# A change to a kernel

A Trainium2 kernel in raw Bass. Each change is traced through the code before it is run; then its result is given, and at the end why.

## The inputs

From the reference program:

~~~python
D_MODEL = 1024
BATCH = 1
SEQ = 512
DEPTH = 1
RET_HEADS = 4
RET_DK = 256
RET_DV = 512
RET_CHUNK = 128
RET_QK_W = RET_HEADS * RET_DK
RET_V_W = RET_HEADS * RET_DV
ATT_GROUPS = ((128, 1), (512, 4), (2048, 16))
N_ATT_GROUPS = len(ATT_GROUPS)
ATT_HEADS_PER_GROUP = 4
ATT_HEAD_DIM = 128
ATT_GROUP_W = ATT_HEADS_PER_GROUP * ATT_HEAD_DIM
N_ATT_HEADS = N_ATT_GROUPS * ATT_HEADS_PER_GROUP
REL_BUCKETS = 32
REL_MAX_DIST = 2048
D_FF = 4 * D_MODEL
N_BRANCHES = 2
RMS_EPS = 1e-6
GN_EPS = 1e-5
ROPE_BASE = 10000.0
IN_SIZES = ([RET_QK_W, RET_QK_W, RET_V_W, RET_V_W]
            + [ATT_GROUP_W] * (3 * N_ATT_GROUPS)
            + [D_MODEL] * N_BRANCHES)
IN_COLS = sum(IN_SIZES)
IN_OFFSETS = [sum(IN_SIZES[:i + 1]) for i in range(len(IN_SIZES) - 1)]
DEPTH_2 = 2
GRID_W = 64
CTX_LEN = 256
N_GROUPS = 4
GROUP_W = D_MODEL // N_GROUPS
HEAD_DIM = 64
N_HEADS = GROUP_W // HEAD_DIM
NA_WIN_ROWS = 8
NA_WIN_COLS = 16
SGU_CHUNK = 128
DIFF_QK_DIM = HEAD_DIM // 2
def setup_inputs(seed=0):
    out = dict(first_inputs(seed))
    for name, value in second_inputs(seed + 1).items():
        if name != "x":
            out[name + "_2"] = value
    return out
def setup_inputs(seed=0):
    import zlib
    import numpy as np
    out = dict(_drawn_inputs(seed))
    spreads = {}
    factors = {'norm1_g': 5.035,
     'ret_gn_g': 8.0,
     'ret_gn_b': 8.0,
     'norm2_g': 3.656,
     'norm1_g_2': 8.0,
     'norm2_g_2': 4.787,
     'na_rpb_2': 38.24,
     'sgu_ln_g_2': 8.0,
     'sgu_ln_b_2': 8.0,
     'sgu_b_2': 8.0,
     'diff_lq1_2': 8.0,
     'diff_lk1_2': 8.0,
     'diff_lq2_2': 8.0,
     'diff_lk2_2': 8.0,
     'diff_subln_g_2': 64.0,
     'final_g_2': 9.058}
    for name, (base, spread) in spreads.items():
        noise = np.random.default_rng([zlib.crc32(name.encode()), seed]).standard_normal(out[name].shape)
        drawn = base * np.exp(spread * noise) if base else spread * noise
        out[name] = __import__('jax').numpy.asarray(drawn.astype(out[name].dtype))
    for name, factor in factors.items():
        out[name] = (out[name] * factor).astype(out[name].dtype)
    return out
~~~

## The kernel

This version passes the check below. Parts that the changes do not touch are left out, as marked.

~~~python
from contextlib import ExitStack
import concourse.bass as bass
from concourse import mybir
F32 = mybir.dt.float32
F32R = mybir.dt.float32r
ALU = mybir.AluOpType
ACT = mybir.ActivationFunctionType
AX = mybir.AxisListType
P = 128
DM = 1024
KT = DM // P
S = 512
SC = 256
FF = 4 * DM
RET_HEADS, RET_DK, RET_DV = 4, 256, 512
# ... lines 16 to 25 left out
GW = 256
HD = 64
# ... lines 28 to 83 left out
class Item:
    def __init__(self, head, tile, of_ctx, group, pos, size):
        self.head, self.tile, self.ctx, self.group, self.pos, self.size = head, tile, of_ctx, group, pos, size
        self.keys = SC if of_ctx else S + SC
def att_items(l):
    its = [Item(h, t, False, h, t, 4) for h in range(4) for t in range(4)]
    if l == 0:
        its += [Item(h, t, True, 4 + h, t, 2) for h in range(4) for t in range(2)]
    return its, 24 * l, 8 * l
def build(nc, d, out):
# ... lines 94 to 102 left out
    with ctx:
        def at(name, shape, dtype, offset):
            return nc.alloc_sbuf_tensor_at(name, shape, dtype, offset=offset)
        def sem(name):
            return ctx.enter_context(nc.semaphore(name))
# ... lines 108 to 140 left out
        lam = at("lam", [P, 4], F32, o + 5056)
# ... lines 142 to 174 left out
        n_sq = [at(f"n_sq{i}", [P, S], F32, F1 + 65536 + 2048 * i) for i in range(2)]
        n_acc = at("n_acc", [P, S], F32, F1 + 69632)
        n_junk = at("n_junk", [P, DM], F32, F1 + 73728)
        n_junkc = at("n_junkc", [P, DM], F32, F1 + 77824)
        n_sqc = at("n_sqc", [P, KT, SC], F32, F1 + 77824)
        n_diag = at("n_diag", [P, 4, P], F32, F1 + 71680)
        n_t = [at(f"n_t{i}", [P, S], F32, F1 + 73728 + 2048 * i) for i in range(2)]
        aqk = at("aqk", [P, 2, GROUPS, 2, S], F32, F1 + 32768)
        av = at("av", [P, GROUPS, 4, 256], F32, F1 + 57344)
        av_raw = [at(f"av_raw{i}", [P, 4, 256], F32, F1 + 4096 + 8192 * i) for i in range(2)]
        bias = at("bias", [P, 4 * S], F32, F1 + 69632)
        bias_g = [at("bias_g0", [P, 2 * P], F32, F1 + 77824), at("bias_g1", [P, 2 * P], F32, F1 + 81920)]
        sb = [at("sb0", [P, 768], F32, CXO), at("sb1", [P, 768], F32, CXO + 3072)]
        pt = at("pt", [P, 6, P], F32, F1 + 78848)
        m_hi = at("m_hi", [P, KT, S], F32R, F1 + 32768)
        m_lo = at("m_lo", [P, KT, S], F32R, F1 + 49152)
        sgb = at("sgb", [P, KT, S], F32, F1 + 65536)
        F2 = F1 + 16384
        mid_hi = [at(f"mid_hi{i}", [P, 4, S], F32R, F2 + 8192 * i) for i in range(2)]
        mid_lo = [at(f"mid_lo{i}", [P, 4, S], F32R, F2 + 16384 + 8192 * i) for i in range(2)]
        midc_hi = [at(f"midc_hi{i}", [P, 4, SC], F32R, F2 + 32768 + 4096 * i) for i in range(2)]
        midc_lo = [at(f"midc_lo{i}", [P, 4, SC], F32R, F2 + 40960 + 4096 * i) for i in range(2)]
        r_t = [at(f"r_t{i}", [P, S], F32, F2 + 49152 + 2048 * i) for i in range(3)]
        x_out = at("x_out", [P, 4, DM], F32, F2)
        CX = at("CX", [P, KT, SC], F32, CXO)
        c_tok = at("c_tok", [P, 2, DM], F32, F1 + 49152)
        hc_hi = at("hc_hi", [P, KT, SC], F32R, F1)
        hc_lo = at("hc_lo", [P, KT, SC], F32R, F1 + 8192)
        sgu = at("sgu", [P, 6, 512], F32, F2)
        fo = at("fo", [P, 2, S], F32, F2 + 12288)
        foc = at("foc", [P, 2, SC], F32, F2 + 16384)
        y_diff = at("y_diff", [P, 6, GW], F32, F2 + 12288)
        y_fo = at("y_fo", [P, 2, S], F32, F2 + 18432)
        y_foc = at("y_foc", [P, 2, SC], F32, F2 + 22528)
        Q2 = F2 + 24576
        naq, nak, dfq, dfk = (at(nm, [P, 2, S], F32, Q2 + 4096 * i) for i, nm in enumerate(("naq", "nak", "dfq", "dfk")))
        naqc, nakc, dfqc, dfkc = (at(nm, [P, 2, SC], F32, Q2 + 16384 + 2048 * i)
                                  for i, nm in enumerate(("naqc", "nakc", "dfqc", "dfkc")))
        nav = at("nav", [P, 6, GW], F32, Q2 + 24576)
        dfv = at("dfv", [P, 6, GW], F32, Q2 + 30720)
        y_sq = at("y_sq", [P, 4, HD], F32, Q2 + 36864)
        y_ss = at("y_ss", [P, 6, 4], F32, Q2 + 37888)
        y_std = at("y_std", [P, 6, 4], F32, Q2 + 37984)
        ln_st = at("ln_st", [P, 6, 6], F32, Q2 + 38080)
        ln_mv = at("ln_mv", [P, 6, 2], F32, Q2 + 38240)
        ln_std = at("ln_std", [P, 6], F32, Q2 + 38304)
        ln_rstd = at("ln_rstd", [P, 6], F32, Q2 + 38336)
        den = at("den", [P, 2, 4], F32, Q2 + 38368)
# ... lines 223 to 229 stand in the diff
        subln = at("subln", [P, HD], F32, Q2 + 40608)
        na_mask = at("na_mask", [P, GRID], F32, Q2 + 40864)
        dft = at("dft", [P, 2, 4, S], F32, H0)
        u_f = at("u_f", [P, 6, 2, GW], F32, H0 + 16384)
        rope2 = at("rope2", [P, 2, S], F32, H0 + 28672)
        ws = at("ws", [P, 4, P], F32, H0 + 32768)
        wst = at("wst", [P, 4, P], F32, H0 + 34816)
        ln_gb = at("ln_gb", [P, 2, GW], F32, H0 + 36864)
        cc = at("cc", [P, 2 * P], F32, H0 + 39424)
        rotm = at("rotm", [P, P], F32, H0 + 40448)
        rot_t = [at(f"rot_t{i}", [P, S], F32, H0 + 40960 + 2048 * i) for i in range(2)]
        dfk_hi = at("dfk_hi", [P, 2, S], F32R, H0 + 43008)
        sbb = [at("sbb0", [P, 768], F32, H0 + 25600), at("sbb1", [P, 768], F32, Q2 + 41120)]
        na_bias = at("na_bias", [P, 4, NB_DR - 1, GRID], F32, H0 + 28672)
        qz_hi = [at(f"qz_hi{i}", [P, 2, S], F32R, H0 + 4096 * i) for i in range(2)]
        qz_lo = [at(f"qz_lo{i}", [P, 2, S], F32R, H0 + 8192 + 4096 * i) for i in range(2)]
        nak_hi = at("nak_hi", [P, 2, S], F32R, Q2 + 8192)
        nakc_hi = at("nakc_hi", [P, 2, SC], F32R, Q2 + 20480)
        nak_lo = at("nak_lo", [P, 2, S], F32R, Q2 + 4096)
        nakc_lo = at("nakc_lo", [P, 2, SC], F32R, Q2 + 18432)
        sba = [at(f"sba{i}", [P, 768], F32, H0 + 16384 + 3072 * i) for i in range(2)]
        pt2 = at("pt2", [P, 6, P], F32, H0 + 22528)
        dfq_hi = at("dfq_hi", [P, 2, S], F32R, F1 + 85152)
        dfqc_hi = at("dfqc_hi", [P, 2, SC], F32R, F1 + 89248)
        dfq_lo = at("dfq_lo", [P, 2, S], F32R, Q2 + 8192)
        dfqc_lo = at("dfqc_lo", [P, 2, SC], F32R, Q2 + 20480)
        qs = at("qs", [P, 8, S], F32R, 8320)
        ks = at("ks", [P, 8, S + SC], F32R, 8320 + 16384)
        qcs = at("qcs", [P, 8, SC], F32R, 8320 + 40960)
        PS = ctx.enter_context(nc.psum_tensor("psum", [P, 8, 512], F32))
        G = [PS[:, i, :] for i in range(4)]
        X0, X1, C0, C1 = (PS[:, i, :] for i in range(4, 8))
        X01 = PS[:, 4:6, :].rearrange("p b n -> p (b n)")[:, 0:768]
        SPAIR = [PS[:, 2 * i:2 * i + 2, :].rearrange("p b n -> p (b n)")[:, 0:768] for i in range(2)]
        S3 = [PS[:, 3 * i:3 * i + 3, :].rearrange("p b n -> p (b n)") for i in range(2)]
        T2 = PS[:, 6:8, :].rearrange("p b n -> p (b n)")[:, 0:768]
        O2 = PS[:, 7, 256:512]
        CB = [C0, C1]
        def result_bank(par, j):
            return CB[par] if j == 2 else G[2 * par + j]
        const_in = sem("const_in")
        vrow_in, vrow3_in = sem("vrow1_in"), sem("vrow3_in")
        x_in = sem("x_in")
        rel_in = sem("rel_in")
        w_in = [sem("w_in0"), sem("w_in1")]
        hi_done, lo_done = sem("w_hi_done"), sem("w_lo_done")
        gemm_done, psum_free = sem("gemm_done"), sem("psum_free")
        vec_t = sem("vec_transposed")
        csil_ready, mod_ready = sem("csil_ready"), sem("mod_ready")
        ada0_in = [sem(f"ada0_in{i}") for i in range(4)]
        ada0_sum, ada0_done = sem("ada0_sum"), sem("ada0_done")
        ada_in = [sem("ada_in0"), sem("ada_in1")]
        ada_sum, ada_mm, ada_evac = sem("ada_sum"), sem("ada_mm"), sem("ada_evac")
        av_out, av_in = [sem("av_out0"), sem("av_out1")], [sem("av_in0"), sem("av_in1")]
        xt_done, xt_read = sem("xt_done"), sem("xt_read")
        rel_ready, u_done, u_read, bias_g_in = (sem(s) for s in ("rel_ready", "u_done", "u_read", "bias_g_in"))
        bias_in = [sem(f"bias_in{r}") for r in range(4)]
        u_out = [sem("u_out0"), sem("u_out1")]
        sq_ready, sq_used, sq_added, ms_ready, std_ready, diag_ready, rstd_ready, nf_ready, nhi_done, hs_ready = (
            sem(s) for s in ("sq_ready", "sq_used", "sq_added", "ms_ready", "std_ready", "diag_ready", "rstd_ready", "nf_ready", "nhi_done", "hs_ready"))
        x_ready, eps_ready = sem("x_ready"), sem("eps_ready")
        csq_ready, csq_used, x_scaled = sem("ctx_squares_ready"), sem("ctx_squares_used"), sem("x_scaled")
        rope_in, decay_in = sem("rope_in"), sem("decay_in")
        roped, s_done, s_masked, pv_done, o_evac, v_centred, gsq_done, var_done, gstd_done, zf_done, zhi_done, zlo_done = (
            sem(s) for s in ("roped", "ret_s_done", "ret_s_masked", "ret_pv_done", "ret_o_evac", "v_centred",
                             "gsq_done", "var_done", "gn_std_done", "z_f32_done", "z_hi_done", "z_lo_done"))
        acc_free = sem("acc_free")
        merged_a = sem("merged_a")
        sc_done, mx_done, exp_done, p_ready, t_done, pt_ready, apv_done, att_hi_done, att_lo_done = (
            sem(s) for s in ("att_scores", "att_max", "att_exp", "att_p", "att_pt_psum", "att_pt",
                             "att_pv", "att_hi", "att_lo"))
        mf_done, mhi_done, mlo_done = sem("merge_f32"), sem("merge_hi"), sem("merge_lo")
        relu_done, midhi_done, midlo_done = sem("relu_done"), sem("mid_hi_done"), sem("mid_lo_done")
        yt_done, yt_evac, out_done = sem("out_transposed"), sem("out_evac"), sem("out_done")
        v3_t, v2_t, v3_done = sem("vec3_transposed"), sem("vec2_transposed"), sem("vec3_done")
        vrow2_in, lam_in, lam_dot, lam_exp = (sem(n_) for n_ in ("vrow2_in", "lam_in", "lam_dot", "lam_exp"))
        rpb_in, nb_out = [sem("rpb_in0"), sem("rpb_in1")], [sem("nb_out0"), sem("nb_out1")]
        ctx_in, ct_done, ct_read = sem("ctx_in"), sem("ct_done"), sem("ct_read")
        cc_in, rope2_in, ws_in, dft_in, ln_in, bb_in = (
            sem(n_) for n_ in ("cc_in", "rope2_in", "ws_in", "dft_in", "ln_in", "bb_in"))
        f1_done, u_evac, rot_done, rot_read, ws_done, wst_ready, f2_done, f2_read = (
# ... lines 311 to 319 stand in the diff
            sem(n_) for n_ in ("na_s", "na_max", "na_exp", "na_t", "na_pt", "na_pv", "na_out"))
        ytp_done, y_hi, y_lo = sem("y_transposed"), sem("y_hi"), sem("y_lo")
        stacked, stacked_c = [sem("stacked0"), sem("stacked1")], sem("stacked_ctx")
        nb_dram = nc.dram_tensor("nb_scratch", [2, 4, GRID, NB_ROW], F32, kind="Internal").ap()
        wada2 = d["ada_w_2"].rearrange("l (k p) n -> l p k n", p=P)
        win2 = d["w_in_2"].rearrange("l (k p) n -> l p k n", p=P)
        wout2 = d["w_out_2"].rearrange("l (k p) n -> l p k n", p=P)
        wf12 = d["w_ff1_2"].rearrange("l (k p) n -> l p k n", p=P)
        wf22 = d["w_ff2_2"].rearrange("l (k p) n -> l p k n", p=P)
        av_dram = nc.dram_tensor("av_scratch", [2, S, 256], F32, kind="Internal").ap()
        u_dram = nc.dram_tensor("u_scratch", [ATT_HEADS, P, UCOLS], F32, kind="Internal").ap()
        win = d["w_in"].rearrange("l (k p) n -> p (l k) n", p=P)
        wro = d["w_ret_out"].rearrange("l (k p) n -> p (l k) n", p=P)
        wao = d["w_att_out"].rearrange("l (k p) n -> p (l k) n", p=P)
        wo = d["w_o"].rearrange("l (k p) n -> p (l k) n", p=P)
        wf1 = d["w_ff1"].rearrange("l (k p) n -> p (l k) n", p=P)
        wf2 = d["w_ff2"].rearrange("l (k p) n -> p (l k) n", p=P)
        wada = d["w_ada"].rearrange("l (k p) n -> p (l k) n", p=P)
        block = ctx.enter_context(nc.Block())
        def feed(sp, load, w1, w2, n0, between=None):
            def first(b, n, p0):
                for j in range(2):
                    load(n + j, (p0 + j) % 2, w1[:, :, bass.ds(512 * b + 256 * j, 256)])
            def second(b, n, p0):
                for j in range(4):
                    load(n + j, (p0 + j) % 2, w2[:, bass.ds(4 * b, 4), 256 * j:256 * j + 256], 4)
            first(0, n0, n0)
            if between is not None:
                between()
            with sp.Fori(0, 3) as i:
                for q in range(2):
                    n = n0 + 2 + 12 * i + 6 * q
                    first(2 * i + q + 1, n, n0)
                    second(2 * i + q, n + 2, n0)
            first(7, n0 + 38, n0)
            second(6, n0 + 40, n0)
            second(7, n0 + 44, n0)
        @block.sync
        def _(sp):
            def load(n, par, src, kt=KT):
                if not (isinstance(n, int) and n < 2):
                    sp.wait_ge(lo_done, n - 1)
                sp.dma_start(raw[par][:, 0:kt], src).then_inc(w_in[par], 16)
            def cols(w, c, k0=0, kt=KT):
                return w[:, k0:k0 + kt, bass.ds(c, 256)]
            sp.dma_start(x_tok[:], d["x"].rearrange("b (t p) n -> p (b t) n", p=P)).then_inc(x_in, 16)
            sp.dma_start(ident[:], d["ident"]).then_inc(const_in, 16)
            for name, (r0, rows) in V1.items():
# ... lines 368 to 375 left out
            for j, name in enumerate(("diff_lq1_2", "diff_lk1_2", "diff_lq2_2", "diff_lk2_2")):
# ... lines 377 to 432 left out
            for l in range(2):
# ... lines 434 to 441 left out
                for half in range(2):
                    sp.dma_start(dft[:, half], d["dft"][half].rearrange("(t p) n -> p t n", p=P)).then_inc(dft_in, 16)
                for half, name in enumerate(("sgu_ln_g_2", "sgu_ln_b_2")):
                    sp.dma_start(ln_gb[:, half], bass.AP(d[name].tensor, l * GW, [[0, P], [1, GW]])).then_inc(ln_in, 16)
                sp.dma_start(subln[:], bass.AP(d["diff_subln_g_2"].tensor, l * HD, [[0, P], [1, HD]])).then_inc(ln_in, 16)
                sp.dma_start(na_mask[:], d["na_mask"]).then_inc(ln_in, 16)
                def stack(dst, c0, w, src, quads, a, half, landed):
                    r0, t0 = 64 * a + 32 * half, 2 * a + half
# ... lines 450 to 452 left out
                sp.wait_ge(df_split, 4 * l + 3)
                for a in range(2):
                    for half in range(2):
                        stack(ks, 0, S, dfk_hi, (0, 1), a, half, stacked[a])
                        stack(ks, 0, S, dfk_lo, (2, 3), a, half, stacked[a])
                        stack(qs, 0, S, dfq_hi, (0, 2), a, half, stacked[a])
                        stack(qs, 0, S, dfq_lo, (1, 3), a, half, stacked[a])
                        stack(ks, S, SC, dfkc_hi, (0, 1), a, half, stacked[a])
                        stack(ks, S, SC, dfkc_lo, (2, 3), a, half, stacked[a])
                if l == 0:
                    sp.wait_ge(df_split, 4)
                    for a in range(2):
                        for half in range(2):
                            stack(qcs, 0, SC, dfqc_hi, (0, 2), a, half, stacked_c)
                            stack(qcs, 0, SC, dfqc_lo, (1, 3), a, half, stacked_c)
# ... lines 468 to 477 left out
                sp.wait_ge(df_s, 24 if l == 0 else 40)
# ... lines 479 to 481 left out
            for i in range(8):
                sp.wait_ge(yt_evac, i + 1)
                c_ = slice(512 * (i // 4), 512 * (i // 4) + 512)
                sp.dma_start(out.rearrange("b (t p) n -> p (b t) n", p=P)[:, i % 4, c_],
                             x_out[:, i % 4, c_]).then_inc(out_done, 16)
            sp.wait_ge(out_done, 128)
        @block.tensor
        def _(pe):
# ... lines 490 to 582 left out
            def twin_sums(ks):
                s = norm_count[0]
                for k in ks:
                    pe.wait_ge(sq_ready, 8 * s + k + 1)
                    for t in range(4):
                        c_ = 16 * t + 2 * k
                        mm = pe.matmul(X1[:, c_:c_ + 2], n_sq[k % 2][:, t * P:(t + 1) * P], g_sq[:, k, :], start=True, stop=True)
# ... lines 590 to 613 left out
            for i, a in enumerate((0, 1, 2, 3, 4, 5, 6, 7, 12, 13, 8, 9, 10, 11)):
# ... lines 615 to 625 left out
            def ada_turn(g, par, vecs=1, bank_=C1):
                pe.wait_ge(ada_sum, 4 * g + 4)
# ... lines 628 to 638 left out
            def ret_head(h, n, with_out, first=False):
# ... lines 640 to 657 left out
                for jb, (dst, c0) in enumerate(((X0, 0), (X1, 0), (C0, 0), (C0, 256))):
# ... lines 659 to 682 left out
            def bias_table(head):
# ... lines 684 to 691 left out
                for c, dst in enumerate((X0, X1)):
# ... lines 693 to 816 left out
            def attention(l, kind, sems, score, values, free, last_copied):
                done_t, pt_ok, p_ok, pv, outs = sems
                its, i0, g0 = att_items(l)
                score(0, its[0])
                score(1, its[1])
                for i in range(len(its) + 1):
                    if i + 2 < len(its):
                        score(i + 2, its[i + 2])
                    if i:
                        it = its[i - 1]
                        pe.wait_ge(pt_ok, i0 + i)
                        nt = it.keys // P
                        if it.pos == 0 and nt <= 4:
                            free(it)
                        for t in range(nt):
                            mm = pe.matmul(O2[:, it.pos * HD:(it.pos + 1) * HD], pt2[:, t, :],
                                           values[:, t + 6 - nt, it.head * HD:(it.head + 1) * HD], start=t == 0, stop=t == nt - 1)
                        mm.then_inc(pv, 1)
                    if i < len(its):
# ... lines 836 to 839 left out
                        for t in range(it.keys // P):
                            if t == 4 and it.pos == 0:
# ... lines 842 to 844 left out
            for l in range(2):
# ... lines 846 to 894 left out
                for c in range(2):
                    pe.wait_ge(rot_read, 4 * l + c + 1)
                    for t in range(4):
                        for half in range(2):
                            mm = pe.matmul((X0, X1)[c][:], u_f[:, t, c, half * P:(half + 1) * P], dft[:, half, t, :],
                                           start=t + half == 0, stop=t == 3 and half == 1)
                    mm.then_inc(f2_done, 1)
                if wc:
                    pe.wait_ge(rot_read, 3)
                    for c in range(2):
                        for t in range(2):
                            for half in range(2):
                                mm = pe.matmul(C0[:, 256 * c:256 * c + 256], u_f[:, 4 + t, c, half * P:(half + 1) * P],
                                               dft[:, half, t, 0:S:2], start=t + half == 0, stop=t == 1 and half == 1)
# ... lines 909 to 911 left out
                for t in range(T):
                    for g in range(4):
                        c_ = (t % 2) * GW + g * HD
                        mm = pe.matmul(G[1 + t // 2][:, c_:c_ + HD], wst[:, g, :], sgu[:, t, GW + g * HD:GW + (g + 1) * HD],
# ... lines 916 to 920 left out
                i0, g0 = att_items(l)[1:]
                def df_score(i, it):
                    tok = slice(it.tile * P, (it.tile + 1) * P)
                    if it.pos == 0:
# ... lines 925 to 928 left out
                    if i >= 2:
                        pe.wait_ge(df_e2, i0 + i - 1)
                    for half in range(2):
                        t_ = 2 * it.head + half
                        q_ = (qcs if it.ctx else qs)[:, t_, tok]
                        for a_, b_ in ([(S, S + SC)] if it.ctx else [(0, SC), (SC, S + SC)] if half else [(0, S), (S, S + SC)]):
                            c_ = 768 * half + a_ - (S if it.ctx else 0)
                            mm = pe.matmul(S3[i % 2][:, c_:c_ + b_ - a_], q_, ks[:, t_, a_:b_], start=True, stop=True)
                    mm.then_inc(df_s, 1)
                its = att_items(l)[0]
                groups = its[-1].group + 1
                def df_free(it):
                    if l:
                        pe.wait_ge(na_out, g0)
                    if g0 + it.group:
                        pe.wait_ge(df_out, g0 + it.group)
                def na_free(it):
                    pe.wait_ge(df_out, g0 + groups)
                    if g0 + it.group:
                        pe.wait_ge(na_out, g0 + it.group)
                attention(l, "diff", (df_t, df_pt, df_comb, df_pv, df_out), df_score, dfv, df_free, lambda: None)
                def na_score(i, it):
# ... lines 951 to 953 left out
                    if it.pos == 0:
                        pe.wait_ge(nqz_ready, g0 + it.group + 1)
                    if i < 2:
                        pe.wait_ge(df_e2, i0 + len(its) - 1 + i)
# ... lines 958 to 965 left out
                attention(l, "na", (na_t, na_pt, na_exp, na_pv, na_out), na_score, nav, na_free,
                          lambda: pe.wait_ge(df_pt, i0 + len(its)))
                pe.wait_ge(na_out, att_items(l)[2] + its[-1].group + 1)
                j = 0
                y0 = 16 * l
                for st in range(2 if wc else 1):
                    for c in range(2, 8):
                        if c == 6 and st == 0:
                            pe.wait_ge(yd_ready, l + 1)
# ... lines 975 to 1009 left out
            for half in range(2):
                pe.wait_ge(x_ready, 4 * half + 4)
                for t in range(4):
                    i = 4 * half + t
                    if i >= 2:
                        pe.wait_ge(yt_evac, i - 1)
                    for k in range(4):
                        mm = pe.transpose(G[i % 2][:, k * P:(k + 1) * P], X[:, 4 * half + k, t * P:(t + 1) * P], ident[:])
                    mm.then_inc(yt_done, 1)
        @block.scalar
        def _(act):
# ... lines 1021 to 1154 left out
            act.activation(lam[:, 0:4], lam[:, 0:4], ACT.Exp).then_inc(lam_exp, 1)
# ... lines 1156 to 1158 left out
            for j in range(4):
# ... lines 1160 to 1165 left out
                for c, src in enumerate((X0, X1, C0)):
# ... lines 1167 to 1331 left out
            for l in range(2):
# ... lines 1333 to 1341 left out
                for u in range(9):
# ... lines 1343 to 1348 left out
                    for i, r_ in enumerate((2, 0, 1) if n + u == C_FIRST else range(WITH_CTX[n + u])):
# ... lines 1350 to 1368 left out
                for j, (whole, part) in enumerate(((dfq, dfq_hi), (dfk, dfk_hi), (dfkc, dfkc_hi), (dfqc, dfqc_hi))[0:4 if wc else 3]):
                    if j < 2:
                        act.wait_ge(rot_read, 4 * l + 2 * j + 2)
                    act.copy(part[:], whole[:]).then_inc(df_hi, 1)
# ... lines 1373 to 1378 left out
                its, i0, g0 = att_items(l)
                N_ = len(its)
                first_of = [it for it in its if it.pos == 0]
                def take_pt(i, it, done_t, pt_ok, pv):
# ... lines 1383 to 1385 left out
                    nt = it.keys // P
                    act.copy(pt2[:, 0:nt, :], T2[:, 0:it.keys].rearrange("p (t n) -> p t n", t=nt)).then_inc(pt_ok, 1)
                def df_exps(i, it):
                    act.wait_ge(df_mx, i0 + i + 1)
                    if i >= 2:
                        act.wait_ge(df_t, i0 + i - 1)
                    if it.pos == 0 and it.group > 1:
                        act.wait_ge(df_out, g0 + it.group - 1)
                    for half, (dst, done) in enumerate(((sba[i % 2], df_e1), (sbb[i % 2], df_e2))):
                        act.activation(dst[:, 0:it.keys], S3[i % 2][:, 768 * half:768 * half + it.keys], ACT.Exp,
                                       bias=dneg[:, i % 2, half:half + 1],
                                       accum_out=dden[:, it.group % 2, half, it.pos:it.pos + 1]).then_inc(done, 1)
# ... lines 1398 to 1402 left out
                for i in range(N_):
# ... lines 1404 to 1412 left out
                    take_pt(i, its[i], df_t, df_pt, df_pv)
                for it in first_of[1:4]:
                    nqz_his(it)
                def na_exps(i, it):
# ... lines 1417 to 1419 left out
                    if it.pos == 0 and it.group > 1:
                        act.wait_ge(na_out, g0 + it.group - 1)
                    act.activation(sba[i % 2][:, 0:it.keys], S3[i % 2][:, 0:it.keys], ACT.Exp, bias=stat2[:, i % 2:i % 2 + 1],
                                   accum_out=den[:, it.group % 2, it.pos:it.pos + 1]).then_inc(na_exp, 1)
                na_exps(0, its[0])
                for i in range(N_):
                    if i + 1 < N_:
                        na_exps(i + 1, its[i + 1])
                    if its[i].pos == its[i].size - 1 and its[i].group + 4 < len(first_of):
                        nqz_his(first_of[its[i].group + 4])
# ... lines 1430 to 1432 left out
                act.wait_ge(ss_ready, l + 1)
                act.activation(y_std[:, 0:T, :], y_ss[:, 0:T, :], ACT.Sqrt, bias=eps_t[:, 0:1],
                               scale=1.0 / HD).then_inc(ystd_ready, 1)
                act.wait_ge(na_out, g0 + its[-1].group + 1)
# ... lines 1437 to 1470 left out
        def _(dve):
# ... lines 1472 to 1498 left out
            def one_over_root(out, tiles=4):
# ... lines 1500 to 1502 left out
                dve.reciprocal(out, n_std[:, c % 2, 0:tiles])
# ... lines 1504 to 1576 left out
            def lam_and_sums():
# ... lines 1578 to 1580 left out
                dve.tensor_reduce(lam[:, 0:4], ldot[:].rearrange("p a b c -> p (a b) c"), AX.X, ALU.add).then_inc(lam_dot, 1)
                dve.wait_ge(v3_done, 2)
                dve.wait_ge(lam_exp, 1)
                for l in range(2):
                    dve.tensor_scalar(lam[:, l:l + 1], lam[:, l:l + 1], lam[:, 2 + l:3 + l], LAM_INIT[l], ALU.subtract, ALU.add)
                dve.drain()
                dve.tensor_scalar(lam[:, 0:2], lam[:, 0:2], -1.0, None, ALU.mult)
                dve.memset(accr[:], 0.0)
            def ada_slot(s, i=None, two=True):
                par, kp = s % 2, s % 4
                acc = ada_acc[s // 4 % 2]
                if kp:
                    dve.drain()
                dve.wait_ge(ada_in[par], 16 * (s // 2 + 1) if i is None else 64 * i + 16 * (s // 2 + 1))
                for kk in range(2):
                    k = 2 * kp + kk
                    if kk:
                        dve.drain()
                    for v in range(2 if two else 1):
                        c_ = csil2[:, v, k:k + 1] if two else csil[:, k:k + 1]
                        if k == 0:
                            last = dve.tensor_scalar(acc[:, v, :], ada_raw[par][:, kk, :], c_, None, ALU.mult)
                        else:
                            last = dve.scalar_tensor_tensor(out=acc[:, v, :], in0=ada_raw[par][:, kk, :], scalar=c_,
                                                            in1=acc[:, v, :], op0=ALU.mult, op1=ALU.add)
                last.then_inc(ada_sum, 1)
# ... lines 1607 to 1627 left out
            def z_f32(h):
                dve.wait_ge(gstd_done, h + 1)
                dve.reciprocal(gn_rstd[:], gn_std[:])
# ... lines 1631 to 1668 left out
            def ret_head(h, n, with_out):
# ... lines 1670 to 1697 left out
                for jb, (src, c0) in enumerate(((X0, 0), (X1, 0), (C0, 0), (C0, 256))):
# ... lines 1699 to 1748 left out
            def att_norm(i):
                dve.wait_ge(exp_done, i + 1)
                dve.reciprocal(stat[:, i % 2, 2:3], stat[:, i % 2, 1:2])
# ... lines 1752 to 1891 left out
            for l in range(2):
# ... lines 1893 to 1923 left out
                    dve.bn_stats(ln_st[:, t, :], sgu[:, t, GW:2 * GW])
                dve.drain()
                for t in range(T):
                    last = dve.bn_aggr(ln_mv[:, t, :], ln_st[:, t, :])
                last.then_inc(mv_ready, 1)
                if wc:
                    ada_take2(23, 1)
                dve.wait_ge(psum_free, R(n + 9))
                dve.wait_ge(rope2_in, 16 * (l + 1))
                for j in range(4):
                    src = (dfq, dfk)[j // 2][:, j % 2, :]
                    dve.wait_ge(rot_done, 4 * l + j + 1)
                    if j >= 2:
                        dve.drain()
                    dve.tensor_tensor(rot_t[j % 2][:], (X0, X1, C0, C1)[j][:], rope2[:, 1, :], ALU.mult)
                    dve.tensor_tensor(src, src, rope2[:, 0, :], ALU.mult)
                    dve.drain()
                    dve.tensor_tensor(src, src, rot_t[j % 2][:], ALU.add).then_inc(rot_read, 1)
                for j, (whole, lo_, hi_) in enumerate(((dfq, dfq_lo, dfq_hi), (dfk, dfk_lo, dfk_hi), (dfkc, dfkc_lo, dfkc_hi),
                                                       (dfqc, dfqc_lo, dfqc_hi))[0:4 if wc else 3]):
                    dve.wait_ge(df_hi, 4 * l + j + 1)
                    dve.tensor_tensor(lo_[:], whole[:], hi_[:].bitcast(F32), ALU.subtract).then_inc(df_split, 1)
                dve.wait_ge(lnstd_ready, l + 1)
                dve.wait_ge(ln_in, 64 * (l + 1))
                dve.reciprocal(ln_rstd[:, 0:T], ln_std[:, 0:T])
                dve.tensor_scalar(subln[:], subln[:], 1.0 - LAM_INIT[l], None, ALU.mult)
                dve.drain()
                for t in range(T):
                    dve.tensor_scalar(sgu[:, t, GW:], sgu[:, t, GW:], ln_mv[:, t, 0:1], ln_rstd[:, t:t + 1],
                                      ALU.subtract, ALU.mult)
                dve.drain()
                v_ = sgu[:, 0:T, GW:]
                dve.tensor_tensor(v_, v_, bc(ln_gb[:, 0, :], T), ALU.mult)
                dve.drain()
                dve.tensor_tensor(v_, v_, bc(ln_gb[:, 1, :], T), ALU.add).then_inc(vn_ready, 1)
                for tt in range(T // 2):
                    dve.wait_ge(sg_done, 3 * l + tt + 1)
                    for g in range(4):
                        u_ = sgu[:, 2 * tt:2 * tt + 2, g * HD:(g + 1) * HD]
                        src = G[1 + tt][:].rearrange("p (t n) -> p t n", t=2)[:, :, g * HD:(g + 1) * HD]
                        last = dve.scalar_tensor_tensor(out=u_, in0=src, scalar=vec3[:, 24 + 4 * l + g:25 + 4 * l + g], in1=u_,
                                                        op0=ALU.add, op1=ALU.mult)
                    last.then_inc(sg_out, 1)
                its, i0, g0 = att_items(l)
                N_ = len(its)
                first_of = [it for it in its if it.pos == 0]
                def df_max(i, it):
                    dve.wait_ge(df_s, i0 + i + 1)
# ... lines 1972 to 1985 stand in the diff
                def take(it, exps, sums, pv, dst, outs):
                    r_ = rden[:, it.group % 2, 0:it.size]
                    dve.wait_ge(exps, i0 + items_before(it))
                    dve.reciprocal(r_, sums[:, 0:it.size])
                    dve.drain()
                    dve.wait_ge(pv, i0 + items_before(it))
                    dve.tensor_tensor(dst, O2[:, 0:it.size * HD].rearrange("p (t n) -> p t n", t=it.size),
                                      bass.AP(r_.tensor, r_.offset, [*r_.ap, [0, HD]]), ALU.mult).then_inc(outs, 1)
                def df_dst(it):
                    t0 = 4 if it.ctx else 0
                    return y_diff[:, t0:t0 + it.size, it.head * HD:(it.head + 1) * HD]
                def df_take(it):
                    take(it, df_e1, dden[:, it.group % 2, 0, :], df_pv, df_dst(it), df_out)
                def df_squares(it):
                    t0 = 4 if it.ctx else 0
                    dst = df_dst(it)
                    dve.tensor_tensor(y_sq[:, 0:it.size, :], dst, dst, ALU.mult)
                    dve.drain()
                    return dve.tensor_reduce(y_ss[:, t0:t0 + it.size, it.head], y_sq[:, 0:it.size, :], AX.X, ALU.add)
                for z in (*qz_hi, *qz_lo):
                    dve.memset(z[:].bitcast(F32), 0.0).then_inc(qz_zero, 1)
                df_max(0, its[0])
                df_max(1, its[1])
                for i in range(N_):
                    df_mix(i, its[i])
                    if i + 2 < N_:
                        df_max(i + 2, its[i + 2])
                    if i and its[i - 1].pos == its[i - 1].size - 1:
                        df_take(its[i - 1])
                def mask_bias(h):
                    dve.tensor_tensor(na_bias[:, h], na_bias[:, h], bc(na_mask[:], NB_DR - 1), ALU.add)
                    dve.drain()
                def na_max(i, it):
                    dve.wait_ge(na_s, i0 + i + 1)
                    if not it.ctx:
                        r0 = 6 - 2 * it.tile
                        dve.tensor_tensor(S3[i % 2][:, 0:S], S3[i % 2][:, 0:S],
                                          na_bias[:, it.head, r0:r0 + 8, :].rearrange("p r c -> p (r c)"), ALU.add)
                        dve.drain()
                    dve.tensor_reduce(stat2[:, i % 2:i % 2 + 1], S3[i % 2][:, 0:it.keys], AX.X, ALU.max,
                                      negate=True).then_inc(na_mx, 1)
                def na_take(it):
                    t0 = 4 if it.ctx else 0
                    take(it, na_exp, den[:, it.group % 2, :], na_pv,
                         sgu[:, t0:t0 + it.size, GW + it.head * HD:GW + (it.head + 1) * HD], na_out)
                def nqz_los(it):
                    dve.wait_ge(nqzhi_done, g0 + it.group + 1)
                    r_ = slice(HD * (it.head % 2), HD * (it.head % 2 + 1))
# ... lines 2034 to 2047 left out
                for i in range(N_):
                    if i < 3:
                        nqz_los(first_of[i + 1])
                    if 3 <= i < 3 + len(first_of):
                        last = df_squares(first_of[i - 3])
                        if i - 3 == len(first_of) - 1:
                            last.then_inc(ss_ready, 1)
                            dve.tensor_tensor(yv, yv, bc(subln[:], 4 * T), ALU.mult)
                    if i and its[i - 1].pos == its[i - 1].size - 1:
                        na_take(its[i - 1])
                    if i + 2 < N_:
                        if its[i + 2].pos == 0 and not its[i + 2].ctx:
# ... lines 2060 to 2062 left out
                    if its[i].pos == its[i].size - 1 and its[i].group + 4 < len(first_of):
                        nqz_los(first_of[its[i].group + 4])
                    if i == 6:
                        lo(n + 9, (n + 9) % 2)
                dve.wait_ge(ystd_ready, l + 1)
                dve.reciprocal(y_ss[:, 0:T, :], y_std[:, 0:T, :])
                dve.drain()
                rv_ = y_ss[:, 0:T, :].rearrange("p t h -> p (t h)")
                dve.tensor_tensor(yv, yv, bass.AP(rv_.tensor, rv_.offset, [*rv_.ap, [0, HD]]), ALU.mult).then_inc(yd_ready, 1)
# ... lines 2072 to 2098 left out
                    norm_diag()
                norm_apply(X, scale2[:, 1, 0, :], mod2[l][:, 0, 24:32], hj)
                hj += 1
                if wc:
                    ctx_diag(G[2 * (n % 2)])
                lo(n + 14, (n + 14) % 2)
                if wc:
                    norm_apply(CX, scale2[:, 1, 1, :], mod2[l][:, 1, 24:32], hj, hc_hi, hc_lo, SC, G[2 * (n % 2)])
                    hj += 1
                feed_forward(n + 13, FU[f"end_{l}"], l + 1, nr, 32 + 48 * l,
                             [mod2[l][:, v, 40:48] for v in range(2)], "_0" if wc else None)
            final_norm(vec3[:, 16:24])
        @block.gpsimd
        def _(pool):
            def load_ada(w, c, kp, par):
                pool.dma_start(ada_raw[par][:], w[:, 2 * kp:2 * kp + 2, bass.ds(c, 512)]).then_inc(ada_in[par], 16)
            def loads(w, c0, s0, groups):
                with pool.Fori(0, groups) as i:
                    for kp in range(4):
                        pool.wait_ge(ada_sum, s0 + 4 * i + kp - 1)
                        load_ada(w, c0 + 512 * i, kp, kp % 2)
            for kp in range(2):
                load_ada(wada, 2048, kp, kp)
            for kp in range(2, 4):
                pool.wait_ge(ada_sum, kp - 1)
                load_ada(wada, 2048, kp, kp % 2)
            loads(wada, 2560, 4, 7)
            loads(wada2[0], 0, 32, 6)
            def nb_load(i):
                if i >= 2:
                    pool.wait_ge(nb_out[i % 2], 16 * (i // 2))
                src = bass.AP(d["na_rpb_2"].tensor, i * NB_DR * (2 * NA_COLS - 1),
                              [[0, GRID], [2 * NA_COLS - 1, NB_DR], [1, 2 * NA_COLS - 1]])
                pool.dma_start(rpb[i % 2][:, :, GRID - NA_COLS:GRID + NA_COLS - 1], src).then_inc(rpb_in[i % 2], 16)
            def nb_store(i):
                pool.wait_ge(rpb_in[i % 2], 16 * (i // 2 + 1))
                pool.dma_start(nb_dram[i // 4, i % 4], rpb[i % 2][:].rearrange("p r w -> p (r w)")).then_inc(nb_out[i % 2], 16)
            for s in range(56, 80):
                pool.wait_ge(ada_sum, s - 1)
                load_ada(wada2[0], 512 * ((s - 32) // 4), s % 4, s % 2)
                if s == 57:
                    pool.wait_ge(hs_ready, 16)
                    for buffer in rpb:
                        pool.memset(buffer[:], 0.0)
                    pool.drain()
                    nb_load(0)
                elif 58 <= s < 66:
                    i = s - 58
# ... lines 2147 to 2153 stand in the diff
    c = {"ident": np.eye(P, dtype=f)}
    half = RET_DK // 2
    inv = (np.float64(10000.0) ** (-np.arange(half, dtype=np.float64) / half)).astype(f)
    ang = (np.arange(S, dtype=f)[None, :] * inv[:, None]).astype(np.float64)
    c["rope1"] = np.stack([np.cos(ang), np.sin(ang)], axis=1).astype(f)
    log_g = np.log1p(-(2.0 ** (-5.0 - np.arange(RET_HEADS))))
    rel = np.arange(S)[None, :] - np.arange(P)[:, None]
    c["decay"] = np.stack([np.where(rel >= 0, np.exp(lg * np.maximum(rel, 0)), 0.0) for lg in log_g]).astype(f) * f(RET_DK ** -0.5)
    oh = np.zeros((33, UCOLS), f)
    def bucket(dist):
        big = 16 + (np.log(f(max(dist, 1)) / f(16)) / f(np.log(2048 / 16)) * f(16)).astype(np.int32)
        return dist if dist < 16 else min(int(big), 31)
    for col in range(1024):
        dist = 511 - col
        if 0 <= dist <= 128:
            oh[bucket(dist), col] = 1
        else:
            oh[32, col] = NEG
    for g, dil, every in ((0, 4, 1), (1, 4, 4)):
        for col in range(256):
            m = 127 - col
            if m >= 0 and m % every == 0:
                oh[bucket(m * dil), 1024 + 256 * g + col] = 1
            else:
                oh[32, 1024 + 256 * g + col] = NEG
    c["onehot"] = oh
    k = np.arange(S, dtype=np.int64)
    ang = 2 * np.pi * ((k[:, None] * k[None, :]) % S) / S
    c["dft"] = (np.stack([np.cos(ang), -np.sin(ang)]) / np.sqrt(S * HD)).astype(f)
    k = np.arange(HD)
    ang = 2 * np.pi * ((k[:, None] * k[None, :]) % HD) / HD
    c["cc"] = np.concatenate([np.kron(np.eye(2), np.cos(ang)), np.kron(np.eye(2), np.sin(ang))], axis=1).astype(f)
    nf = DIFF_D // 4
    inv = (np.float64(10000.0) ** (-np.arange(nf, dtype=np.float64) / nf)).astype(f)
    t = np.arange(S)
    by_axis = [(t // GRID).astype(f), (t % GRID).astype(f)]
    ang = np.stack([by_axis[(p % DIFF_D) // (2 * nf)] * inv[p % nf] for p in range(P)]).astype(np.float64)
    c["rope2"] = np.stack([np.cos(ang), np.sin(ang)], axis=1).astype(f)
    rot = np.zeros((P, P), f)
    for m in range(P):
        if (m % (2 * nf)) < nf:
            rot[m + nf, m] = -1
        else:
            rot[m - nf, m] = 1
    c["rotm"] = rot
    col = np.arange(GRID)
    start = np.clip(col - NA_COLS // 2, 0, GRID - NA_COLS)
# ... lines 2201 to 2221 left out
~~~

## The check

Each version is built for the chip and then run in the instruction-level simulator with its race detector on. The run must end, and the outputs must be finite and agree with the reference within bounds. A version can fail by a data race, a semaphore race, a deadlock, NaN or inf, wrong values, a read of memory that it has not written, or a refusal by the build. The simulator fills memory that was never written with NaN and refuses most reads of bytes that still belong to an earlier tile. The race detector takes semaphore waits and drains, with what follows from them, as order. Queue order serves between TensorE's matmuls and transposes, except in the row-tile case below; on another engine it does not order a compute instruction's write after an earlier compute instruction's read, whatever the distance. It also counts as data races, when nothing orders them, two engines on one PSUM bank and 32-partition quadrant, reads included; two matmuls from different row tiles of one tiling mode into one bank and quadrant; and two Pool instructions in which different Q7 cores both read or both write the same 16 partitions, the cores being counted from each operand's start partition. A wait on an engine's compute instruction covers its earlier compute instructions. Most reads of SBUF or PSUM bytes last written under another tensor's name are refused, padding included.

## Change 1, to the kernel above

~~~diff
--- before.py
+++ after.py
@@ -223,7 +223,8 @@
         rden = at("rden", [P, 2, 4], F32, Q2 + 38400)
         dden = at("dden", [P, 2, 2, 4], F32, Q2 + 38432)
         dneg = at("dneg", [P, 2, 2], F32, Q2 + 38496)
-        drec = at("drec", [P, 2], F32, Q2 + 38528)
+        drec = at("drec", [P, 2, 2], F32, Q2 + 38528)
+        minus = at("minus", [P, 1], F32, Q2 + 38560)
         dfk_lo = at("dfk_lo", [P, 2, S], F32R, Q2 + 12288)
         dfkc_lo = at("dfkc_lo", [P, 2, SC], F32R, Q2 + 22528)
         dfkc_hi = at("dfkc_hi", [P, 2, SC], F32R, Q2 + 38560)
@@ -311,9 +312,9 @@
             sem(n_) for n_ in ("f1_done", "u_evac", "rot_done", "rot_read", "ws_done", "wst_ready", "f2_done", "f2_read"))
         mv_ready, lnstd_ready, vn_ready, sg_done, sg_out = (
             sem(n_) for n_ in ("ln_stats", "ln_std_ready", "v_normed", "sgu_mm", "sgu_out"))
-        (df_s, df_split, df_mx, df_e1, df_e2, df_comb, df_t, df_pt, df_pv, df_out, ss_ready, ystd_ready, yd_ready, df_hi,
+        (df_s, df_split, df_coef, df_mx, df_e1, df_e2, df_comb, df_t, df_pt, df_pv, df_out, ss_ready, ystd_ready, yd_ready, df_hi,
          nqz_ready, qz_zero, nqzhi_done, nk_hi, nk_split) = (
-            sem(n_) for n_ in ("df_s1", "df_split", "df_max", "df_e1", "df_e2", "df_comb", "df_t", "df_pt", "df_pv", "df_out",
+            sem(n_) for n_ in ("df_s1", "df_split", "df_coefficient", "df_max", "df_e1", "df_e2", "df_comb", "df_t", "df_pt", "df_pv", "df_out",
                                "df_squares", "df_std", "df_normed", "df_hi", "nqz_ready", "qz_zero",
                                "nqz_hi_done", "nk_hi", "nk_split"))
         na_s, na_mx, na_exp, na_t, na_pt, na_pv, na_out = (
@@ -1972,14 +1973,9 @@
                     both = S3[i % 2].rearrange("p (h n) -> p h n", h=2)[:, :, 0:it.keys]
                     dve.tensor_reduce(dneg[:, i % 2, :], both, AX.X, ALU.max, negate=True).then_inc(df_mx, 1)
                 def df_mix(i, it):
-                    dve.wait_ge(df_e2, i0 + i + 1)
-                    d1, d2 = (dden[:, it.group % 2, half, it.pos:it.pos + 1] for half in range(2))
-                    dve.reciprocal(drec[:, 0:1], d2)
-                    dve.drain()
-                    dve.tensor_scalar(drec[:, 1:2], drec[:, 0:1], d1, lam[:, l:l + 1], ALU.mult, ALU.mult)
-                    dve.drain()
+                    dve.wait_ge(df_coef, i0 + i + 1)
                     p1 = sba[i % 2][:, 0:it.keys]
-                    dve.scalar_tensor_tensor(out=p1, in0=sbb[i % 2][:, 0:it.keys], scalar=drec[:, 1:2], in1=p1,
+                    dve.scalar_tensor_tensor(out=p1, in0=sbb[i % 2][:, 0:it.keys], scalar=drec[:, i % 2, 1:2], in1=p1,
                                              op0=ALU.mult, op1=ALU.add).then_inc(df_comb, 1)
                 def items_before(it):
                     return sum(x.size for x in its if x.pos == 0 and x.group <= it.group)
@@ -2147,7 +2143,31 @@
                     if i < 7:
                         nb_load(i + 1)
                     nb_store(i)
-            loads(wada2[1], 0, 80, 12)
+            loads(wada2[1], 0, 80, 4)
+            for kp in range(2):
+                pool.wait_ge(ada_sum, 96 + kp - 1)
+                load_ada(wada2[1], 2048, kp, kp)
+            def coefficients(l):
+                its, i0 = att_items(l)[0:2]
+                pool.wait_ge(df_mx, i0 + 1)
+                pool.memset(minus[:], -1.0)
+                for i, it in enumerate(its):
+                    d1, d2 = (dden[:, it.group % 2, half, it.pos:it.pos + 1] for half in range(2))
+                    r_, c_ = drec[:, i % 2, 0:1], drec[:, i % 2, 1:2]
+                    pool.wait_ge(df_e2, i0 + i + 1)
+                    if i == 0:
+                        pool.drain()
+                    pool.tensor_tensor(r_, d2, minus[:], ALU.pow)
+                    pool.drain()
+                    pool.tensor_tensor(c_, r_, d1, ALU.mult)
+                    pool.drain()
+                    pool.tensor_tensor(c_, c_, lam[:, l:l + 1], ALU.mult).then_inc(df_coef, 1)
+            coefficients(0)
+            for kp in range(2, 4):
+                pool.wait_ge(ada_sum, 96 + kp - 1)
+                load_ada(wada2[1], 2048, kp, kp % 2)
+            loads(wada2[1], 2560, 100, 7)
+            coefficients(1)
 def constants():
     import numpy as np
     f = np.float32
~~~

### Trace

1. The hunks in order.
   - Allocation: `drec` grows from [P,2] to [P,2,2] at Q2+38528, and `minus` [P,1] F32 is new at Q2+38560.
   - Semaphores: `df_coef` is added to the tuple of names, in the same place on both sides.
   - DVE `df_mix`: the wait on `df_e2`, the reciprocal, the two drains and the product go. A wait on `df_coef` comes, and the scalar becomes `drec[:, i % 2, 1:2]`.
   - Pool: `loads(wada2[1], 0, 80, 12)` is cut into pieces, with `coefficients(0)` and `coefficients(1)` between and after. These read `dden`, `minus` and `lam`, and write `drec`.

2. Ada slot counts. Before: 12 groups of 4 from slot 80, so slots 80 to 127.
   - After: 4 groups give 80..95, then kp 0 and 1 are 96 and 97, then 98 and 99, then `loads(..., 2560, 100, 7)` gives 100..127.
   - Columns: group 4 starts at 512*4 = 2048 and group 5 at 2560.
   - Waits: slot s waits `ada_sum >= s-1`. Slot 97 waits 96, and 98 waits 97.
   - The parity is kp % 2, equal to s % 2. The count agrees.

3. Can Pool and DVE wait on each other for ever? Pool enters `coefficients(0)` once `ada_sum` reaches 96.
   - DVE has `ada_take2(23, 1)` before the layer 0 rotation. Group 23 would end at slot 95 by the numbering of `4 * g + 4`, which gives 96.
   - Slots 96 and 97 are then prefetched. Slots 98 and up come only after the 24 coefficients.
   - No printed line of the layer 0 attention takes a slot. The bodies of the take functions are left out. No cycle shows on the printed lines.

4. `drec` reuse. Pool writes `drec[:, i % 2]` for item i after `df_e2 >= i0+i+1`. The previous reader of that slot is `df_mix(i-2)`.
   - ACT issues the exps of item i after `df_t >= i0+i-1`, the transpose of item i-2. PE passes `df_comb` for that item first, as `attention` takes it for `p_ok`.
   - For i=2 that is `df_t >= 1` and `df_comb` 1; for i=23, `df_t >= 22`. The DVE read is over by then.
   - In bytes, `drec` now covers 38528..38543, clear of `dneg`, which ends at 38512.

5. Does `df_mix` lose the order of its probabilities? `df_coef >= i0+i+1` comes from Pool's last multiply, which follows Pool's `df_e2 >= i0+i+1`. ACT issues `df_e1` before `df_e2` for the same item, so both `sba` and `sbb` are covered.
   - Totals: 24 increments in layer 0; in layer 1, i0 = 24 and 16 more. They match the waits, with Pool the only incrementer.

6. Pool's chain. The memset of `minus`, then the drain at i == 0, then pow reads `minus`.
   - A drain separates pow from the product and the product from the in-place multiply by `lam`.
   - The next item's pow goes to the other slot. Every operand is SBUF over partitions 0 to 127, so each Q7 core keeps its own 16.
   - The Trainium skill (GPSIMD Engine Reference) warns that consecutive Pool instructions are no barrier between cores; no cross-core read occurs here.
   - The skill does not say whether pow is accepted on Pool.
   - Values: d2^-1 * d1 * lam, the same product as before, and `lam` already carries its minus sign.

7. `lam` and `dden`. DVE wrote `lam` long before the reduce that increments `df_mx`, and Pool waits `df_mx` before the loop. `dden` comes from ACT and is covered by `df_e2`. When ACT reuses the group slot it waits `df_out` of group-1, meaning two groups back finished, and `df_out` follows that group's `df_mix`, hence Pool's reads. This closes.

8. The bytes of `minus`. `minus` covers Q2+38560..38563. `dfkc_hi = at("dfkc_hi", [P, 2, SC], F32R, Q2 + 38560)` covers 38560..40607. So `minus` is the first word of `dfkc_hi`, chunk 0, key column 0, on all 128 partitions.
   - Who still reads that word when the memset runs?
   - Readers of `dfkc_hi`: the DVE subtract into `dfkc_lo`, which increments `df_split`, and the SP copies `stack(ks, S, SC, dfkc_hi, (0, 1), a, half, stacked[a])` for a = 0 and 1.
   - The subtract is on DVE before the `df_mx` reduce, so it is ordered.

9. The SP copies against the memset. The memset waits only `df_mx >= i0+1`, which follows `df_s >= i0+1`, the scores of item 0: head 0, tile 0.
   - Those scores read `ks[:, t_, ...]` with t_ = 0 and 1.
   - In `stack`, `r0, t0 = 64 * a + 32 * half, 2 * a + half`. So a = 0 reads partitions 0..63 and fills the slices beginning at 0 and 1. a = 1 reads partitions 64..127 and fills those beginning at 2 and 3, which head 1 reads.
   - The two halves land on separate semaphores, `stacked[0]` and `stacked[1]`. Head 0 needs only the first.
   - PE's waits at `it.pos == 0`, lines 925 to 928, are left out, so which one head 0 takes is not visible. The split makes a wait on `stacked[0]` for head 0 and `stacked[1]` for head 1 the natural reading.

10. Could anything else order the a = 1 copies before the memset? Items 0 to 3 are all head 0, and `df_max` waits nothing but `df_s`.
    - SP issues the a = 1 copies after the a = 0 copies with no wait between.
    - The Trainium skill (DMA: Bandwidth & Descriptors) states that completion is not FIFO per issuing engine and that only the full semaphore count orders data. Even then, `stacked[0]` lies on earlier copies than those of a = 1.
    - So the read of partitions 64..127, word 0 of `dfkc_hi`, by an a = 1 copy and the Pool write of `minus` are left unordered. The same arises in layer 1, where the memset waits `df_mx >= 25`.

11. Reverse direction: ACT rewrites `dfkc_hi` in layer 1 after Pool's last reads of `minus`. Those precede `df_coef` 24, then `df_mix` and the later stages of layer 0, so that side is ordered.

12. Weighing. Counts, coefficient values, slot reuse and the Pool chain hold. The fault met first is the overlay of `minus` on `dfkc_hi` while the second half of the key stacking may still be reading it. A late copy could also meet bytes written under another name, but the unordered pair is independent of timing and is expected to be reported first. The residual doubt is the unseen PE wait. The forecast is a data race.

Verdict before the run: it fails with a data race (chance of passing: 20 in 100).

### Result

The version failed with a data race.

~~~text
RaceCondition: Single-core race (core 0)
WRITE(minus_184) without proper synchronization with prior op READ(dfkc_hi_187) that updates stacked1 to 160, but this WRITE only waited on stacked1 >= 0. The prior op is SDMA packets on HWDGE queue of SP (qSPDynamicHW) engines 0,1,2,3,4,5,6,7,8,9,10,11,12,13,14,15 (#221 on engine 0).
Prior Instruction I-663 :  SP DMACopy out=[dt.float32@ks_220_set+198656:[[6144, 32], [3072, 2], [1, 256]]] in=[dt.float32@dfkc_hi_187_set+32768:[[512, 32], [256, 2], [1, 256]]] queue=qSPDynamicHW mode=Copy oob_is_err=True cce_op=AluOpType.bypass single_packet=False ant_dge_precooked=False  update:S[stacked1]+=16
Current Instruction I-20106 :  PL Memset wait:S[df_max]>=1 out=[dt.float32@minus_184_set:[[1, 128], [1, 1]]] mode=Const constant=3212836864 
~~~

## Trying a fix

Steps 8 to 10 found this: I-20106, the Pool memset of `minus`, waits `df_max` >= 1 but nothing on `stacked1`, which I-663's read of `dfkc_hi` raises to 160. The line placing `minus` at Q2 + 38560 is at fault; its word needs bytes outside `dfkc_hi`.

~~~diff
--- before.py
+++ after.py
@@ -224,6 +224,6 @@
         dden = at("dden", [P, 2, 2, 4], F32, Q2 + 38432)
         dneg = at("dneg", [P, 2, 2], F32, Q2 + 38496)
-        drec = at("drec", [P, 2, 2], F32, Q2 + 38528)
-        minus = at("minus", [P, 1], F32, Q2 + 38560)
+        drec = at("drec", [P, 3, 2], F32, Q2 + 38528)
+        minus = drec[:, 2, 0:1]
         dfk_lo = at("dfk_lo", [P, 2, S], F32R, Q2 + 12288)
         dfkc_lo = at("dfkc_lo", [P, 2, SC], F32R, Q2 + 22528)
~~~

`drec` now takes 24 bytes, 38528 to 38551, and ends before `dfkc_hi` at 38560. The constant at 38544 touches neither coefficient slot, and sharing the tensor avoids a second allocation's padding. Counts and waits stay unchanged. What remains is a fault hidden by the early stop, such as Pool's `ALU.pow` or a slot taken in a left-out line while Pool waits in `coefficients`; both look unlikely. Chance of passing: 85 in 100.

The patched version passed the check.

The run confirms that moving the constant into `drec` removes the reported pair and that no second fault shows in the check; the patched version was not run on a chip. This cures the fault: no wait was added, and Pool still computes the coefficients. Nothing is given up except the separate tensor. A wait on the full count of `stacked[1]` for the layer, before the memset, would also order it after the a = 1 copies, at the cost of tying Pool to them; this was not run.

## Why change 1 failed

The deciding rule is the message's: a write needs order after an earlier DMA read of its bytes. The Trainium skill (DMA: Bandwidth & Descriptors) agrees that only the full completion count shows that the data has landed. Before the change there was no `minus`, so Pool did not write these bytes.

On a chip a late copy could carry -1.0 into `ks` as a key; not run.

The trace in hindsight. Steps 8 to 10 decided it, and they hold. Step 9 guessed the wait in the left-out lines of `df_score`; the message shows only that the memset had no count of `stacked1` behind it. Step 10's "with no wait between" rested on the left-out body of `stack`, and step 4's order of `df_comb` before the transpose on left-out lines of `attention`. The layer 1 form in step 10, at `df_mx` 25, was not reached in the failing version; the patched version lacks it, since its constant is in `drec`. The pass shows that the check accepts pow on Pool, the slot counts and the coefficient chain; it settles nothing about the chip.

To carry over. When a new scratch word is placed at a hand-written address, add up the bytes of every tensor at or across that address. Find what orders the new write after every earlier read and write of those bytes, whether a wait, a drain or what follows from them; where the earlier access is a DMA copy and the new write a compute instruction's, as here, that order has to include the copy's completion. Then check that later writes of the bytes come after the scratch word's last read.
